# A change to a kernel

A Trainium2 kernel in raw Bass. Each change is traced through the code before it is run; then its result is given, and at the end why.

## The inputs

From the reference program:

~~~python
D_MODEL = 1024
BATCH = 1
SEQ = 256
DEPTH = 2
D_FF = 2816
FFN_HALF = 0.5
DN_HEAD_DIM = 128
DN_HEADS = D_MODEL // 128
DN_WIDTH = DN_HEADS * DN_HEAD_DIM
DN_CONV = 4
DN_CHUNK = 64
SB_HEAD_DIM = 128
SB_HEADS = D_MODEL // 128
SB_WIDTH = SB_HEADS * SB_HEAD_DIM
SB_BLOCK = 128
IN_SIZES = (3 * DN_WIDTH, DN_WIDTH, DN_HEADS, DN_HEADS, SB_WIDTH, SB_WIDTH, SB_WIDTH, D_MODEL, D_MODEL)
N_IN = 4 * DN_WIDTH + 2 * DN_HEADS + 3 * SB_WIDTH + 2 * D_MODEL
RMS_EPS = 1e-6
L2_EPS = 1e-6
HEAD_DIM = 64
MLA_HEADS = 6
MLA_NOPE = 64
MLA_ROPE = 32
MLA_V = 64
MLA_Q_RANK = 256
MLA_KV_RANK = 128
ROPE_THETA = 10000.0
MLA_Q_BLOCK = 128
MOBA_HEADS = 6
MOBA_BLOCK = 256
MOBA_TOPK = 3
MOBA_Q_CHUNK = 32
DIL_PATTERNS = ((128, 1), (512, 4), (2048, 16))
DIL_GROUP_HEADS = 4
DIL_HEADS = DIL_GROUP_HEADS * len(DIL_PATTERNS)
N_ALIBI = DIL_HEADS + MOBA_HEADS
N_BRANCHES = 3
NORM_EPS = 1e-6
NEG_INF = -1e30
MLA_IN = MLA_Q_RANK + MLA_KV_RANK + MLA_ROPE
MLA_OUT = MLA_HEADS * MLA_V
def setup_inputs(seed=0):
    out = dict(first_inputs(seed))
    for name, value in second_inputs(seed + 1).items():
        if name != "x":
            out[name + "_2"] = value
    return out
def setup_inputs(seed=0):
    import zlib
    import numpy as np
    out = dict(_drawn_inputs(seed))
    spreads = {}
    factors = {'ffn1_norm_2': 8.0,
     'mix_norm_2': 8.0,
     'q_norm_2': 8.0,
     'kv_norm_2': 8.0,
     'ffn2_norm_2': 8.0,
     'final_norm_2': 5.171}
    for name, (base, spread) in spreads.items():
        noise = np.random.default_rng([zlib.crc32(name.encode()), seed]).standard_normal(out[name].shape)
        drawn = base * np.exp(spread * noise) if base else spread * noise
        out[name] = jnp.asarray(drawn.astype(out[name].dtype))
    for name, factor in factors.items():
        out[name] = (out[name] * factor).astype(out[name].dtype)
    return out
~~~

## The kernel

This version passes the check below. Parts that the changes do not touch are left out, as marked.

~~~python
from contextlib import ExitStack
import numpy as np
import concourse.bass as bass
from concourse import mybir
F32 = mybir.dt.float32
F32R = mybir.dt.float32r
ACT = mybir.ActivationFunctionType
ALU = mybir.AluOpType
AX = mybir.AxisListType
ds = bass.ds
P = 128
D = 1024
# ... lines 13 to 23 left out
HEADS = 8
# ... lines 25 to 51 left out
    at, where = 0, {}
# ... lines 53 to 115 left out
        self.base, self.loads, self.items, self.before = base, list(loads), items, before
# ... lines 117 to 154 left out
def build(nc, a, consts_dram, out_dram):
    where = const_table()[1]
    ncol = max(b for _, b in where.values())
    with ExitStack() as ctx:
        top = [(nc.sbuf_base + 63) // 64 * 64]
        def put(name, shape, dt=F32, at=None):
            here = top[0] if at is None else at
            t = nc.alloc_sbuf_tensor_at(name, [P] + shape, dt, offset=here)
            size = 4 * int(np.prod(shape))
            if at is None:
                top[0] = (here + size + 63) // 64 * 64
            assert here + size <= nc.sbuf_usable_end, (name, here + size, nc.sbuf_usable_end)
            return t
# ... lines 168 to 189 left out
        beyond = shared + 94208
# ... lines 191 to 207 left out
        C = {k: consts[:, lo:hi] for k, (lo, hi) in where.items()}
        ident, ones = C["ident"], C["ones"]
        bank = [ctx.enter_context(nc.psum_tensor(f"bank{b}", [P, 512], F32)) for b in range(8)]
        pair = [b[:, :].rearrange("p (c t) -> p c t", c=2) for b in bank]
        def sem(name):
            return ctx.enter_context(nc.semaphore(name))
# ... lines 214 to 273 left out
        b4 = [b[:, :].rearrange("p (h n) -> p h n", h=4) for b in bank]
        def tok(c):
            return slice(P * c, P * c + P)
        def bc(ap, n):
            return ap.unsqueeze(2).to_broadcast([P, ap.shape[1], n])
        def over(ap, n):
            return ap.unsqueeze(1).to_broadcast([P, n, ap.shape[1]])
        def rows(w):
            return w.rearrange("(k p) n -> p k n", p=P)
        def cols(w, at, n=256):
# ... lines 284 to 313 left out
        def split_lo(dve, p, j):
            slot, kind = j % RING, p.items[j][0]
            dve.wait_ge(s_hi, p.base + (j + 1))
            dve.tensor_tensor(lo_of(kind, slot), as_loaded(kind, slot),
                              hi_of(kind, slot).bitcast(F32), ALU.subtract).then_inc(s_lo, 1)
        def split_lo_half(dve, p, j, h, done):
# ... lines 320 to 322 left out
            dve.tensor_tensor(w_lo[slot][:, s], raw[slot][:, s], w_hi[slot][:, s].bitcast(F32),
                              ALU.subtract).then_inc(done, 1)
# ... lines 325 to 381 left out
        def bring_gain(sp, p, row):
            sp.lower_val(row.offset * 4)
            sp.wait_ge(s_lo, p.raw_freed(0))
            sp.dma_start(gain[:, :], row.partition_broadcast(P)).then_inc(s_gain, 16)
        def update_dve(dve, q, c, order, done, scale):
# ... lines 387 to 391 left out
            dve.scalar_tensor_tensor(out=x[:, t, half(n)], in0=bank[2 * t + n][:, :], scalar=scale,
                                     in1=x[:, t, half(n)], op0=ALU.mult, op1=ALU.add).then_inc(s_x, 1)
# ... lines 394 to 398 left out
        def gain_dve(dve, q, c, order):
# ... lines 400 to 402 left out
            dve.tensor_tensor(xg[:, c, :], x[:, t, half(n)], gain[:, half(n)], ALU.mult).then_inc(s_xg, 1)
        def first_gain_dve(dve, c):
            t, n = BY_HALVES[c]
            dve.wait_ge(s_xT, c + 1)
            dve.tensor_tensor(b4[2 * t + n], b4[2 * t + n], bc(C["first_gain"][:, 4 * n:4 * n + 4], P),
                              ALU.mult).then_inc(s_x0, 1)
        def low_dve(dve, q, c, order):
            src, hi, lo = turned_x(order, c)
            dve.wait_ge(s_xhi, 4 * q + (c + 1))
            dve.tensor_tensor(lo, src, hi.bitcast(F32), ALU.subtract).then_inc(s_xlo, 1)
# ... lines 413 to 483 left out
        def first_ffn_dve(dve, p, update):
            def low(h, ready, count, done):
                dve.wait_ge(ready, count)
                dve.tensor_tensor(first_rows(w_lo, h), first_rows(raw, h), first_rows(w_hi, h).bitcast(F32),
                                  ALU.subtract).then_inc(done, 1)
            def second_item(h, ready, count, done):
                s = slice(1024 * h, 1024 * h + 1024)
                dve.wait_ge(ready, count)
                dve.tensor_tensor(w_lo[1][:, s], raw[1][:, s], w_hi[1][:, s].bitcast(F32), ALU.subtract).then_inc(done, 1)
            def low_block(k):
                s = slice(512 * k, 512 * k + 512)
                dve.wait_ge(s_first_hi, k + 1)
                dve.tensor_tensor(w_lo[0][:, s], raw[0][:, s], w_hi[0][:, s].bitcast(F32),
                                  ALU.subtract).then_inc(s_first_lo, 1)
# ... lines 498 to 559 left out
        def from_mixer_dve(dve, q, p, update):
# ... lines 561 to 565 left out
            dve.tensor_tensor(first_rows(w_lo, 0), first_rows(raw, 0), first_rows(w_hi, 0).bitcast(F32),
                              ALU.subtract).then_inc(s_late_lo, 1)
# ... lines 568 to 588 left out
        def turn_vecs_pe(pe):
            pe.wait_ge(s_gains, 16 * n_gains)
            for b in range(4):
                n = ROWS1 if b < 2 else ROWS2
                mm = pe.transpose(bank[7][:, P * b:P * b + n], vrows[0:n, b, :], ident[0:n, 0:n])
            mm.then_inc(s_vT, 1)
        def vecs_dve(dve):
            dve.wait_ge(s_vT, 1)
            for b in range(4):
                n = ROWS1 if b < 2 else ROWS2
                ins = dve.tensor_copy(vecs[b // 2][:, b % 2, 0:n], bank[7][:, P * b:P * b + n])
            ins.then_inc(s_vecs, 1)
            dve.wait_ge(s_rest, 16 * n_rest)
            dve.tensor_copy(ident_r[:, :], ident)
# ... lines 603 to 608 stand in the diff
            act.wait_ge(s_x, 4 * q + (c + 1))
            act.activation(squared[:, t, half(n)], x[:, t, half(n)], ACT.Square,
                           accum_out=squares[:, c:c + 1]).then_inc(s_sq, 1)
            act.drain()
        def token_root_act(act, q, t):
            act.wait_ge(s_base, NT * (q // 3) + (t + 1))
            act.activation(root[:, t:t + 1], squares[:, 2 * t + 1:2 * t + 2], ACT.Sqrt, bias=mean_square[:, t:t + 1],
# ... lines 616 to 634 left out
        def mean_square_dve(dve, q, t):
            dve.wait_ge(s_sq, mixers(q) + (2 * t + 1))
            dve.tensor_scalar(mean_square[:, t:t + 1], squares[:, 2 * t:2 * t + 1], 1.0 / D, EPS, ALU.mult,
                              ALU.add).then_inc(s_base, 1)
        def scaled_gain_dve(dve, q, t):
# ... lines 640 to 644 left out
            for n in range(2):
                dve.scalar_tensor_tensor(out=xg[:, 2 * t + n, :], in0=x[:, t, half(n)], scalar=rstd[:, t:t + 1],
                                         in1=gain[:, half(n)], op0=ALU.mult, op1=ALU.mult).then_inc(s_xg, 1)
# ... lines 648 to 746 left out
        def ffn_pe(pe, p, q, f):
            early, rows_first, h0 = f == 0, by_rows(f), turned_before(f)
# ... lines 749 to 925 left out
        def third_sum_pool(pool, gate_w, gate_at, up_w, up_at):
# ... lines 927 to 931 left out
            pool.dma_start(at[:, :, 0, :], cols(gate_w, (u + 1) * 256 + gate_at)[:, lower, :],
                           accum_op=ALU.add).then_inc(s_third, 16)
            pool.dma_start(at[:, :, 1, :], cols(up_w, (u + 1) * 256 + up_at)[:, lower, :],
                           accum_op=ALU.add).then_inc(s_third, 16)
# ... lines 936 to 1039 left out
        def ffn_dve(dve, p, q, f):
            h0 = turned_before(f)
            def lo(kind, u):
# ... lines 1043 to 1048 left out
                dve.tensor_tensor(w_lo[p.slots[j]][:, :], src[:, :], w_hi[p.slots[j]][:, :].bitcast(F32),
                                  ALU.subtract).then_inc(s_lo, 1)
            def hide(u, t, up, gate):
                dve.wait_ge(s_gact, gate_done(f, u, t))
                dve.scalar_tensor_tensor(out=hidden[u % 2][:, t, :], in0=up, scalar=rstd[:, t:t + 1], in1=gate,
                                         op0=ALU.mult, op1=ALU.mult).then_inc(s_hid[t], 1)
            def hide_from_bank(u, t):
                hide(u, t, bank[gate_bank(u) + t][:, 256:512], gate_act[:, t, :])
            def lo_hidden_rows(t):
                dve.wait_ge(s_hhi, h0 + UNITS + t)
                dve.tensor_tensor(hid_lo[0][:, :, tok(t)], pair[6][:, :, tok(t)], hid_hi[0][:, :, tok(t)].bitcast(F32),
                                  ALU.subtract).then_inc(s_hlo, 1)
            def lo_hidden(u):
                par = u % 2
                dve.wait_ge(s_hhi, h0 + u + 1)
                dve.tensor_tensor(hid_lo[par][:, :, :], pair[6 + par], hid_hi[par][:, :, :].bitcast(F32),
                                  ALU.subtract).then_inc(s_hlo, 1)
# ... lines 1066 to 1069 left out
            def sum_t1(u):
# ... lines 1071 to 1075 left out
                dve.tensor_tensor(t14[:, :], b12[:, :], raw[p.raws[j]][:, :], ALU.add).then_inc(s_sums, 1)
            def sum_t2(u):
# ... lines 1078 to 1081 left out
                dve.tensor_tensor(t2[:, :], b22[:, :], t14[:, :], ALU.add).then_inc(s_sums, 1)
            def sum_t3(u):
                dve.tensor_tensor(b12[:, :], b22[:, :], b12[:, :], ALU.add).then_inc(s_sums, 1)
            def sum_t4(u):
# ... lines 1086 to 1088 left out
                dve.tensor_tensor(t14[:, :], t2[:, :], raw[p.raws[j]][:, :], ALU.add).then_inc(s_sums, 1)
# ... lines 1090 to 1093 left out
            def mixed_lo(i):
                dve.wait_ge(s_xsumhi, mixed_count(f, i))
                dve.tensor_tensor(mix_lo[i][:, :, :], mixed[i][:, :, :], mix_hi[i][:, :, :].bitcast(F32),
                                  ALU.subtract).then_inc(s_xsumlo, 1)
# ... lines 1098 to 1155 left out
            def two(u):
# ... lines 1157 to 1165 left out
                dve.tensor_tensor(u2[:, :], bank[4][:, :], p1[:, :], ALU.subtract).then_inc(s_outs, 1)
# ... lines 1167 to 1169 left out
                dve.tensor_tensor(u2[:, :], u2[:, :], bank[5][:, :], ALU.subtract).then_inc(s_outs, 1)
                lo("g0", u + 2)
                used("t3", u)
                dve.tensor_tensor(u3[:, :], bank[4][:, :], p1[:, :], ALU.subtract).then_inc(s_outs, 1)
                dve.wait_ge(s_copied, count(COPIES, f, u, "p5"))
                dve.wait_ge(s_outs, count(OUTS, f, u, "u3"))
                dve.tensor_tensor(p5[:, :], u3[:, :], p5[:, :], ALU.subtract).then_inc(s_outs, 1)
                used("t4", u)
                dve.tensor_tensor(u3[:, :], bank[5][:, :], u3[:, :], ALU.subtract).then_inc(s_outs, 1)
# ... lines 1179 to 1192 left out
        def out_pe(pe, p, j0, ready, count, sizes, second=None):
            first = [sum(sizes[:i]) for i in range(len(sizes))]
            last = len(sizes) - 1
            def part(i, kk, t, n):
# ... lines 1197 to 1204 left out
            for i in range(last - 1):
                item(i)
                for kk in range(sizes[i]):
                    for t in range(NT):
                        for n in range(2):
                            mm = part(i, kk, t, n)
# ... lines 1211 to 1213 left out
            def finish(pe, c, order):
                t, n = order[c]
                for i in (last - 1, last):
                    if c == 0:
                        item(i)
                    for kk in range(sizes[i]):
                        mm = part(i, kk, t, n)
# ... lines 1221 to 1227 left out
        kqT = put("dn_kqT", [2, HEADS, T], at=shared)
        kT, qT = kqT[:, 0, :, :], kqT[:, 1, :, :]
        vT = put("dn_vT", [HEADS, T], at=shared + 16384)
        sq_ = put("sb_qT", [HEADS, T], at=shared + 24576)
        sk_ = put("sb_kT", [HEADS, T], at=shared + 32768)
# ... lines 1233 to 1236 left out
        gate_a = put("gate_a", [NT, D], at=shared)
        conv_acc = [put(f"conv_acc{r}", [2, T], at=shared + 53248 + 2048 * r) for r in range(2)]
        sb_sq = put("sb_squares", [4, P], at=shared + 51200)
        sb_tok = [put(f"sb_tokens{r}", [NT, 256], at=shared + 49152 + 4096 * r) for r in range(2)]
        Mi = put("l_t", [NT, HEADS, P], at=shared + 57344)
        At = put("attn_t", [NT, HEADS, P], at=shared + 65536)
# ... lines 1243 to 1252 stand in the diff
        Ed = put("diag_blocks", [32, 32], at=early)
        Xd = put("diag_inverse", [32, 32], at=early + 4096)
        outer = put("outer", [32 * 32], at=early + 8192)
        XdT = put("diag_inverse_t", [32, 32], at=early + 8192)
        Ti = put("inv", [NT, HEADS, 64], at=early)
        Ui = put("inv_t", [NT, HEADS, P], at=early + 4096)
        w0 = put("w0", [HEADS, P], at=shared + 57344)
        st1 = put("state1", [HEADS, P], at=shared + 61440)
        coupled = qT[:, :, 0:P]
        w1 = qT[:, :, 0:P]
        o_sq = [put(f"o_sq{c}", [HEADS, P], at=shared + 16384 + 4096 * c) for c in range(NT)]
# ... lines 1264 to 1266 left out
        soft_hi = put("soft_hi", [2, 384], F32R, at=beyond + 8832)
        soft_lo = put("soft_lo", [2, 384], F32R, at=beyond)
        tri_r = put("neg_tri_r", [P], F32R, at=beyond + 11904)
        all_r = put("neg_ones_r", [P], F32R, at=beyond + 12416)
        small_at = shared + 89088
        small = {}
        for name, n in (("u", 16), ("absu", 16), ("softp", 16), ("graw", 8), ("gcum", 8), ("key", 8),
                        ("lnss", 8), ("ninv", 8), ("negc", 8), ("kend", 8), ("ssk", 8), ("ssq", 8), ("sso", 8),
                        ("rso", 8), ("alog_e", 8), ("egc", 8)):
            small[name] = put("sm_" + name, [2, n], at=small_at)
# ... lines 1277 to 1284 left out
        l_dram = nc.dram_tensor("l_t_scratch", [P, NT * HEADS, P], F32, kind="Internal").ap()
        t_dram = nc.dram_tensor("inv_scratch", [P, NT * HEADS, 64], F32, kind="Internal").ap()
        u_dram = nc.dram_tensor("inv_t_scratch", [P, NT * HEADS, P], F32, kind="Internal").ap()
        s_read = sem("proj_read_act")
        s_readv = sem("proj_read_dve")
        s_tap = sem("conv_first_tap")
        s_conv = sem("conv_done")
        s_silu = sem("conv_silu")
        s_kqt = sem("kq_turned")
        s_ksq = sem("kq_squares")
        s_kss = sem("kq_sums")
        s_sm_d = sem("gates_dve")
# ... lines 1297 to 1303 stand in the diff
        s_egb = sem("row_decays")
        s_kkq = sem("kk_kq")
        s_la = sem("l_and_attention")
        s_qd = sem("q_decayed")
        s_vt = sem("v_turned")
        s_r = sem("rhs_ready")
        s_zero = sem("scratch_zeroed")
# ... lines 1311 to 1358 left out
        K0, BA0, Q0, V0 = (KINDS1.index(k) for k in ("k", "ba", "q", "v"))
# ... lines 1360 to 1390 left out
        def bring_phase(sp, p, parts, before=None):
# ... lines 1392 to 1429 left out
        def store_l(sp, l, G):
            sp.wait_ge(s_la, l * 4 + (2 * G + 2))
# ... lines 1432 to 1456 left out
        def mixer1_pe(pe, pm, po, q, l):
            pe.wait_ge(s_rest, 16 * n_rest)
            first_tokens(pe, pm, q)
            for j in range(2, N1):
# ... lines 1461 to 1496 left out
                if 2 <= j - K0 <= 5:
                    turn_kq_pe(pe, l, j - K0 - 2)
                if 2 <= j - Q0 <= 5:
                    turn_kq_pe(pe, l, 4 + j - Q0 - 2)
                if j == K0:
                    turn_ba_pe(pe, l)
                if j == K0 + 9:
# ... lines 1504 to 1524 left out
        def turn_kq_pe(pe, l, n):
# ... lines 1526 to 1530 left out
            for c in range(NT):
                for h in range(2):
                    mm = pe.transpose(b4[KQ_BANK[n % 2]][:, 2 * c + h, :], src[:, 2 * i + h, tok(c)], ident)
            mm.then_inc(s_kqt, 1)
        def turn_ba_pe(pe, l):
            wait_read(pe, l, BA0)
            for c in range(NT):
                mm = pe.transpose(bank[6][:, 64 + 32 * c:96 + 32 * c], ba_rows[0:32, tok(c)], ident[0:32, 0:32])
            mm.then_inc(s_bat, 1)
        def delta_gates_pe(pe, l):
            pe.wait_ge(s_sm_d, l * 3 + 2)
# ... lines 1542 to 1555 stand in the diff
            G, c = p // 2, p % 2
            pe.wait_ge(s_silu, l * 12 + (6 if G == 0 else 8))
            if p == 1:
                pe.wait_ge(s_ksq, l * 8 + 8)
            else:
                pe.wait_ge(s_la, l * 4 + (0, 0, 1, 3)[p])
            for h in range(4):
                mm = pe.matmul(key_products(p, h // 2)[:, h % 2], kT[:, 4 * G + h, tok(c)], kqT[:, :, 4 * G + h, tok(c)],
                               start=True, stop=True)
            mm.then_inc(s_kkq, 1)
        def turn_v_pe(pe, l, i):
# ... lines 1567 to 1569 left out
            else:
                pe.wait_ge(s_sm_d, l * 3 + 3)
            for h in range(2):
                for c in range(NT):
                    mm = pe.transpose(b4[6][:, 2 * h + c, :], vT[:, 2 * i + h, tok(c)], ident)
            mm.then_inc(s_vt, 1)
        def turn_sb_pe(pe, l, n):
# ... lines 1577 to 1581 left out
            for h in range(2):
                for t in range(NT):
                    mm = pe.transpose(b4[5][:, 2 * h + t, :], sb_tok[n % 2][:, t, P * h:P * h + P], ident)
# ... lines 1585 to 1587 left out
        def stick_scores_pe(pe, l, r):
# ... lines 1589 to 1593 left out
            for i in range(2):
# ... lines 1595 to 1597 left out
                pe.matmul(b[:, :].rearrange("p (a n) -> p a n", a=4)[:, 0:3:2, :], ident_r[:, :],
                          over(neg_r[:, :], 2), start=True, stop=False, skip_group_check=True)
# ... lines 1600 to 1623 left out
        def delta_pe(pe, l, step):
# ... lines 1625 to 1686 left out
            if step == 11:
                for g in range(2):
                    pe.wait_ge(s_on, l * 2 + (g + 1))
                    for h in range(4 * g, 4 * g + 4):
                        for c in range(NT):
                            mm = pe.transpose(b4[(6, 7, 2, 3)[h // 2]][:, 2 * (h % 2) + c, :],
                                              (zs_first if h < 4 else zs)[:, c, P * h:P * h + P], ident)
# ... lines 1694 to 1707 left out
        def out1_pe(pe, po, l):
            def turned(n):
                for t in range(NT):
                    pe.wait_ge(s_mg, l * 4 + (2 * n + t + 1))
                    for k in range(4):
                        at = 512 * n + P * k
                        mm = pe.transpose(b4[4 + 2 * n + t][:, k, :], gate_b[:, t, at:at + P], ident)
# ... lines 1715 to 1727 left out
        def mixer1_act(act, pm, po, q, l):
            act.wait_ge(s_rest, 16 * n_rest)
            if l == 0:
                act.dma_start(u_dram, zeros[:, :].bitcast(F32).unsqueeze(1).to_broadcast([P, NT * HEADS, P])
# ... lines 1732 to 1738 left out
                act.activation((kT, qT, vT)[j // 4][:, 2 * (j % 4):2 * (j % 4) + 2, :], conv_acc[j % 2][:, :, :],
                               ACT.Silu).then_inc(s_silu, 1)
            for j, (kind, arg) in enumerate(pm.items):
                if 3 <= j - K0 <= 6:
                    kq_squares_act(act, l, j - K0 - 3)
                if 3 <= j - Q0 <= 6:
# ... lines 1745 to 1750 stand in the diff
                    row_decays_act(act, l, (j - SPREAD0 - 1) // 2)
                for r in range(4):
                    if j == SBK[r] + 7:
                        stick_out_act(act, l, r)
                    if j == SBK[r] + 6:
                        stick_weights_act(act, l, r)
# ... lines 1757 to 1784 left out
                elif kind in ("sbq", "sbk"):
# ... lines 1786 to 1788 left out
                    act.activation(sb_sq[:, :, :], b4[bank1(j)], ACT.Square).then_inc(s_sbsq, 1)
# ... lines 1790 to 1799 left out
                if 1 <= j - K0 <= 12:
                    silu(j - K0 - 1)
# ... lines 1802 to 1805 left out
                if j == 8 and l == 0:
                    act.dma_start(t_dram, zeros[:, 0:64].bitcast(F32).unsqueeze(1).to_broadcast([P, NT * HEADS, 64])
# ... lines 1808 to 1815 left out
                if j == LEVEL0 + 9:
                    act.wait_ge(s_oss, l + 1)
                    act.activation(small["sso"][:, :, :], small["rso"][:, :, :], ACT.Sqrt).then_inc(s_oroot, 1)
            out1_act(act, po, l)
        def kq_squares_act(act, l, n):
# ... lines 1821 to 1823 left out
            if n < 4:
                act.activation(k_tokens[:, 2 * n:2 * n + 2, :], b4[KQ_BANK[n % 2]][:, 0:2, :], ACT.Copy)
            act.activation(kq_sq[:, :, :], b4[KQ_BANK[n % 2]], ACT.Square).then_inc(s_ksq, 1)
        def delta_gates_act(act, l):
            act.wait_ge(s_sm_d, l * 3 + 1)
            act.activation(small["absu"][:, :, :], small["u"][:, :, :], ACT.Abs)
            act.activation(small["alog_e"][:, 0:1, :], dta[:, 1, l:l + 1, :], ACT.Exp)
            act.drain()
            act.activation(small["softp"][:, :, :], small["absu"][:, :, :], ACT.Exp, scale=-1.0)
            act.drain()
            act.activation(small["absu"][:, :, :], small["softp"][:, :, :], ACT.Ln, bias=eps_col[:, 2:3])
# ... lines 1835 to 1840 stand in the diff
            act.activation(small["kend"][:, :, :], small["kend"][:, :, :], ACT.Exp).then_inc(s_sm_a, 1)
        def decays_act(act, l, p):
            act.wait_ge(s_dm, l * 4 + (p + 1))
            if p == 0:
                act.activation(small["ninv"][:, :, :], small["ninv"][:, :, :], ACT.Exp, scale=0.5)
            act.activation(De[p % 2][:, :, :], De[p % 2][:, :, :], ACT.Exp).then_inc(s_De, 1)
        def row_decays_act(act, l, G):
            act.wait_ge(s_dm, l * 4 + (2 * G + 2))
            if G:
                act.wait_ge(s_qd, l * 2 + 1)
            act.activation(egb[:, :, :], b4[2], ACT.Exp).then_inc(s_egb, 1)
# ... lines 1852 to 1876 left out
        def delta_act(act, l, step):
            def wait_pe(n):
                act.wait_ge(s_dnp, l * 9 + n)
            def copy(dst, banks, done):
                for i in range(2):
                    ins = act.activation(dst[:, 4 * i:4 * i + 4, :], b4[banks[i]], ACT.Copy)
# ... lines 1883 to 1911 left out
        def out1_act(act, po, l):
            def merged_hi(n):
                for t in range(NT):
                    act.wait_ge(s_mt, l * 4 + (2 * n + t + 1))
                    act.activation(xn_hi[:, 4 * n:4 * n + 4, tok(t)], b4[4 + 2 * n + t], ACT.Copy).then_inc(s_mhi, 1)
# ... lines 1917 to 1924 left out
        def mixer1_dve(dve, pm, po, q, l):
            dve.wait_ge(s_rest, 16 * n_rest)
            for j, (kind, arg) in enumerate(pm.items):
# ... lines 1928 to 1960 left out
                if kind == "b" and arg[1]:
# ... lines 1962 to 1964 left out
                    for t in range(NT):
# ... lines 1966 to 1969 left out
                        dve.tensor_tensor(gate_b[:, t, part_b], bank[t][:, :], gate_b[:, t, part_b],
                                          ALU.mult).then_inc(s_readv, 1)
# ... lines 1972 to 1986 left out
        def conv_dve(dve, l, j):
# ... lines 1988 to 1990 left out
            for back in range(1, 4):
                for c in range(2):
                    ins = dve.scalar_tensor_tensor(
                        out=acc[:, c, back:T], in0=src[:, c, 0:T - back], scalar=conv_weight(l, i, back, c),
                        in1=acc[:, c, back:T], op0=ALU.mult, op1=ALU.add)
# ... lines 1996 to 1998 left out
        def kq_sums_dve(dve, l, n):
            dst = small[("ssk", "ssq")[n // 4]][:, :, 2 * (n % 4):2 * (n % 4) + 2]
            dve.wait_ge(s_ksq, l * 8 + (n + 1))
            dve.tensor_reduce(dst, kq_sq[:, :, :].rearrange("p (c h) n -> p c h n", c=NT), AX.X,
                              ALU.add).then_inc(s_kss, 1)
        def delta_gates_dve(dve, l, j):
            if j == 6:
                ba, turned_ba = small["absu"], bank[6][:, 64:128].rearrange("p (c a h) -> p c a h", c=2, a=2)
# ... lines 2007 to 2009 left out
                dve.tensor_tensor(ba[:, :, :], turned_ba[:, :, 0, :], ba[:, :, :], ALU.add)
                dve.drain()
                dve.tensor_scalar(small["u"][:, :, 0:HEADS], ba[:, :, 0:HEADS], -1.0, None, ALU.mult)
                dve.tensor_tensor(small["u"][:, :, HEADS:2 * HEADS], ba[:, :, HEADS:2 * HEADS],
                                  dta[:, 0, l:l + 1, :].to_broadcast([P, 2, HEADS]), ALU.add).then_inc(s_sm_d, 1)
            if j == 8:
                dve.wait_ge(s_sm_a, l * 2 + 1)
                dve.scalar_tensor_tensor(out=small["softp"][:, :, :], in0=small["u"][:, :, :], scalar=0.0,
# ... lines 2018 to 2030 stand in the diff
                dve.wait_ge(s_sm_p, l + 1)
                dve.tensor_copy(small["gcum"][:, :, :], bank[6][:, 0:16].rearrange("p (c h) -> p c h", c=2))
                dve.drain()
                dve.tensor_tensor(small["key"][:, :, :], small["gcum"][:, :, :], small["lnss"][:, :, :], ALU.add)
# ... lines 2035 to 2040 stand in the diff
        def logs_dve(dve, l, p):
            G, c = p // 2, p % 2
            dve.wait_ge(s_gb, l * 4 + (p + 1))
            if p >= 2:
                dve.wait_ge(s_la, l * 4 + (p - 1))
            for h in range(4):
                ins = dve.scalar_tensor_tensor(out=De[p % 2][:, h, :], in0=b4[2][:, h, :],
                                               scalar=small["key"][:, c, 4 * G + h:4 * G + h + 1], in1=C["decay_mask"],
                                               op0=ALU.subtract, op1=ALU.add)
            ins.then_inc(s_dm, 1)
        def l_and_attention_dve(dve, l, p):
            G, c = p // 2, p % 2
            dve.wait_ge(s_De, l * 4 + (p + 1))
            dve.wait_ge(s_kkq, l * 4 + (p + 1))
            for i in range(2):
                o, h, d = key_products(p, i), slice(4 * G + 2 * i, 4 * G + 2 * i + 2), De[p % 2][:, 2 * i:2 * i + 2, :]
                dve.tensor_tensor(Mi[:, c, h, :], o[:, :, 0, :], d, ALU.mult)
                ins = dve.tensor_tensor(At[:, c, h, :], o[:, :, 1, :], d, ALU.mult)
            ins.then_inc(s_la, 1)
        def rhs_dve(dve, l, i):
            dve.wait_ge(s_vt, l * 4 + (i + 1))
            for h in range(2):
                n = 2 * i + h
                ins = dve.tensor_tensor(vT[:, n, :].rearrange("p (c n) -> p c n", c=NT), b4[6][:, 2 * h:2 * h + 2, :],
                                        bc(small["ninv"][:, :, n], P), ALU.mult)
            ins.then_inc(s_r, 1)
        def sb_sums_dve(dve, l, n):
            dve.wait_ge(s_sbsq, l * 8 + (n + 1))
            dve.tensor_reduce(sb_ss[:, :], sb_sq[:, :, :], AX.X, ALU.add).then_inc(s_sbss, 1)
        def sb_scale_dve(dve, l, j, n):
# ... lines 2071 to 2075 left out
            dve.tensor_tensor(sb_tok[n % 2][:, :, :].rearrange("p t (h n) -> p (t h) n", h=2), b4[bank1(j)],
                              bc(sb_rn[:, :], P), ALU.mult).then_inc(s_readv, 1)
        def sb_ready_dve(dve, l, n):
# ... lines 2079 to 2082 left out
            dve.tensor_scalar(dst, pair[5], vecs[0][:, l, col:col + 1], float(P) ** 0.5 if is_k else 1.0, ALU.mult,
                              ALU.mult).then_inc(s_sbr, 1)
        def stick_softplus_dve(dve, l, r):
            dve.wait_ge(s_ln, l * 4 + (r + 1))
            for i in range(2):
                w = sticks[r % 2][:, i, :]
                dve.scalar_tensor_tensor(out=w, in0=stick_bank(r, i)[:, 0:384], scalar=0.0, in1=w,
                                         op0=ALU.max, op1=ALU.add).then_inc(s_sp, 1)
        def stick_halves_dve(dve, l, r):
            dve.wait_ge(s_sphi, l * 4 + (r + 1))
            dve.tensor_tensor(soft_lo[:, :, :], sticks[r % 2][:, :, :], soft_hi[:, :, :].bitcast(F32),
                              ALU.subtract).then_inc(s_splo, 1)
        def stick_out_dve(dve, l, r):
            for i in range(2):
                h = 2 * r + i
                dve.wait_ge(s_obhi, l * 8 + (h + 1))
                dve.tensor_tensor(ob_lo[:, h, :], stick_bank(r, i)[:, 0:256], ob_hi[:, h, :].bitcast(F32),
                                  ALU.subtract).then_inc(s_oblo, 1)
        def delta_dve(dve, l, step):
            def wait_pe(n):
                dve.wait_ge(s_dnp, l * 9 + n)
            if step == 1:
# ... lines 2105 to 2108 left out
                dve.tensor_scalar(Ui[64:96, :, :, 96:128], out[64:96], -1.0, None, ALU.mult).then_inc(s_dnd, 1)
            if step == 2:
                dve.wait_ge(s_ksq, l * 8 + 4)
                dve.wait_ge(s_sm_a, l * 2 + 2)
                dve.tensor_tensor(k_tokens[:, :, :], k_tokens[:, :, :], bc(small["kend"][:, 0, :], P),
                                  ALU.mult).then_inc(s_dnd, 1)
# ... lines 2115 to 2128 left out
            if step == 8:
# ... lines 2130 to 2134 left out
                dve.scalar_tensor_tensor(out=small["rso"][:, :, :], in0=small["sso"][:, :, :], scalar=1.0 / P,
                                         in1=small["rso"][:, :, :], op0=ALU.mult, op1=ALU.add).then_inc(s_oss, 1)
            if step == 9:
# ... lines 2138 to 2141 left out
                for g in range(2):
                    for h in range(4 * g, 4 * g + 4):
                        for c in range(NT):
                            o = b4[((2, 5), (3, 4))[c][h // 4]][:, h % 4, :]
                            z = (zs_first if h < 4 else zs)[:, c, P * h:P * h + P]
                            ins = dve.scalar_tensor_tensor(out=z, in0=o, scalar=small["rso"][:, c, h:h + 1], in1=z,
                                                           op0=ALU.mult, op1=ALU.mult)
                    ins.then_inc(s_on, 1)
            if step == 11:
                out_gain = vecs[0][:, l, V_DN_OUT:V_DN_OUT + 1]
                for i in range(4):
                    dve.wait_ge(s_oat, l * 2 + (i // 2 + 1))
                    src, s = pair[(6, 7, 2, 3)[i]], slice(2 * i, 2 * i + 2)
                    dve.tensor_scalar(oa_hi[:, s, :], src, out_gain, None, ALU.mult)
                    dve.drain()
                    dve.scalar_tensor_tensor(out=oa_lo[:, s, :], in0=src, scalar=out_gain,
                                             in1=oa_hi[:, s, :].bitcast(F32), op0=ALU.mult,
                                             op1=ALU.subtract).then_inc(s_oalo, 1)
        def out1_dve(dve, pm, po, l):
            def merged(n, t):
# ... lines 2162 to 2165 left out
                dve.tensor_tensor(gate_a[:, t, half(n)], bank[4 + 2 * n + t][:, :], gate_a[:, t, half(n)], ALU.mult)
                dve.drain()
                dve.tensor_tensor(gate_b[:, t, half(n)], gate_a[:, t, half(n)], gate_b[:, t, half(n)],
                                  ALU.add).then_inc(s_mg, 1)
            def merged_lo(n):
                for t in range(NT):
                    dve.wait_ge(s_mhi, l * 4 + (2 * n + t + 1))
                    s = slice(4 * n, 4 * n + 4)
                    dve.tensor_tensor(xn_lo[:, s, tok(t)], b4[4 + 2 * n + t], xn_hi[:, s, tok(t)].bitcast(F32),
                                      ALU.subtract).then_inc(s_mlo, 1)
# ... lines 2176 to 2183 left out
            merged(1, 1)
            split_lo(dve, po, 5)
            split_lo(dve, po, 6)
            merged_lo(1)
            split_lo(dve, po, 7)
            split_lo(dve, po, 8)
            def update(dve, q, c, order):
# ... lines 2191 to 2205 stand in the diff
                qd = qT[:, 4 * G:4 * G + 4, tok(1)]
                pool.tensor_tensor(qd, qd, egb[:, :, :], ALU.mult).then_inc(s_qd, 1)
            solve_pool(pool, l)
        def solve_pool(pool, l):
            n = 64
            flat = Xd[0:n, :, :].rearrange("p i c -> p (i c)")
            pool.wait_ge(s_gb, l * 4 + 4)
# ... lines 2213 to 2218 left out
            for j in range(31):
# ... lines 2220 to 2222 left out
                pool.tensor_tensor(t, Ed[0:n, j, j + 1:32].unsqueeze(2).to_broadcast([n, m, k]),
                                   Xd[0:n, j, 0:k].unsqueeze(1).to_broadcast([n, m, k]), ALU.mult)
                pool.drain()
                ins = pool.tensor_tensor(below, below, t, ALU.subtract)
# ... lines 2227 to 2243 left out
        S = put("scores", [3, 384], at=shared + 79872)
# ... lines 2245 to 2254 left out
        lsq_hi = put("latent_sq_hi", [2, T], F32R, at=beyond)
        lsq_lo = put("latent_sq_lo", [2, T], F32R, at=beyond + 2048)
# ... lines 2257 to 2261 left out
        part = [put(f"part{i}", [512], at=shared + 55296 + 2048 * i) for i in range(6)]
# ... lines 2263 to 2423 left out
        def transposes_pe(pe, l, n):
            pe.wait_ge(s_D, l * 16 + (n + 1))
            pe.transpose(turned_tile(8), S[:, 2, 2 * P:3 * P], ident).then_inc(s_E8, 1)
# ... lines 2427 to 2475 left out
        def out_lo_dve(dve, l, n):
# ... lines 2477 to 2479 left out
            dve.tensor_tensor(lo[:, i, :], bank[7][:, 0:T], hi[:, i, :].bitcast(F32), ALU.subtract).then_inc(s_L, 1)
# ... lines 2481 to 2511 left out
        def mixer2_pe(pe, pm, po, q, l):
            first_tokens(pe, pm, q)
            for j, (kind, _) in enumerate(MIX2):
# ... lines 2515 to 2557 left out
                if j == CKV + 2:
                    pe.wait_ge(s_lsqlo, l + 1)
                    pe.matmul(pair[5], ones_r[:, :], lsq_hi[:, :, :], start=True, stop=False)
                    pe.matmul(pair[5], ones_r[:, :], lsq_lo[:, :, :], start=False, stop=True).then_inc(s_lss, 1)
# ... lines 2562 to 2706 left out
        def mixer2_dve(dve, pm, po, q, l):
            for j, (kind, _) in enumerate(MIX2):
# ... lines 2709 to 2743 left out
                if j == CKV + 4:
                    dve.wait_ge(s_lhi, l + 1)
                    dve.tensor_tensor(c_lo[:, :, :], latent[:, :, :], c_hi[:, :, :].bitcast(F32),
                                      ALU.subtract).then_inc(s_llo, 1)
            return out2_dve(dve, po, l)
        def latent_squares_dve(dve, l):
# ... lines 2750 to 2754 left out
            dve.tensor_tensor(lsq_lo[:, :, :], lsq[:, 1:3, :], lsq_hi[:, :, :].bitcast(F32),
                              ALU.subtract).then_inc(s_lsqlo, 1)
# ... lines 2757 to 2773 left out
        def key_copies_dve(dve, l):
            dve.wait_ge(s_upr, l * 8 + 6)
            dve.tensor_copy(km[64:96, :, :], kr[64:96, :].unsqueeze(1).to_broadcast([32, 6, T])).then_inc(s_rope, 1)
# ... lines 2777 to 2816 left out
        def out2_act(act, po, l):
            def merged_hi(n):
                for t in range(NT):
                    act.wait_ge(s2_mt, l * 4 + (2 * n + t + 1))
                    act.activation(xn_hi[:, 4 * n:4 * n + 4, tok(t)], b4[TURNED_BANK[n] + t], ACT.Copy).then_inc(s2_mhi, 1)
# ... lines 2822 to 2830 left out
        def out2_dve(dve, po, l):
# ... lines 2832 to 2841 left out
            def merged(n, t):
# ... lines 2843 to 2851 left out
                dve.tensor_tensor(merged2[:, t, half(n)], part[3 * t][:, :], part[3 * t + 2][:, :],
                                  ALU.add).then_inc(s2_mg, 1)
            def merged_lo(n):
                for t in range(NT):
                    dve.wait_ge(s2_mhi, l * 4 + (2 * n + t + 1))
                    s = slice(4 * n, 4 * n + 4)
                    dve.tensor_tensor(xn_lo[:, s, tok(t)], b4[TURNED_BANK[n] + t], xn_hi[:, s, tok(t)].bitcast(F32),
                                      ALU.subtract).then_inc(s2_mlo, 1)
# ... lines 2860 to 2979 left out
        def _(dve):
# ... lines 2981 to 3015 left out
            dve.tensor_scalar(xg[:, 1, :], xg[:, 1, :], rstd[:, 0:1], None, ALU.mult).then_inc(s_y, 1)
# ... lines 3017 to 3019 left out
            dve.scalar_tensor_tensor(out=xg[:, 3, :], in0=x[:, 1, half(1)], scalar=rstd[:, 1:2], in1=gain[:, half(1)],
                                     op0=ALU.mult, op1=ALU.mult).then_inc(s_y, 1)
# ... lines 3022 to 3041 left out
~~~

## The check

Each version is built for the chip and then run in the instruction-level simulator with its race detector on. The run must end, and the outputs must be finite and agree with the reference within bounds. A version can fail by a data race, a semaphore race, a deadlock, NaN or inf, wrong values, a read of memory that it has not written, or a refusal by the build. The simulator fills memory that was never written with NaN and refuses most reads of bytes that still belong to an earlier tile.

## Change 1, to the kernel above

~~~diff
--- before.py
+++ after.py
@@ -603,6 +603,7 @@
             dve.tensor_copy(tri_r[:, :], C["neg_tri"])
             dve.tensor_copy(all_r[:, :], C["neg_ones"])
             dve.tensor_copy(ones_r[:, :], ones)
+            dve.tensor_tensor(pick[:, :], ident[:, 0:16], ident[:, 32:48], ALU.add)
             dve.tensor_copy(neg_r[:, :], C["sb_neg"]).then_inc(s_masks, 1)
         def chunk_square_act(act, q, c):
             t, n = BY_ROWS[c]
@@ -1243,10 +1244,8 @@
         early = shared + 73728
         De = [put(f"decay{r}", [4, P], at=early + 2048 * r) for r in range(2)]
         egb = put("decay_rows", [4, P], at=early + 4096)
-        gt_hi = [put(f"log_rows{r}_hi", [4, P], F32R, at=early + 6144 + 2048 * r) for r in range(2)]
-        gt_lo = [put(f"log_rows{r}_lo", [4, P], F32R, at=beyond + 2048 * r) for r in range(2)]
-        graw_hi = put("sm_graw_hi", [2, 8], F32R, at=beyond + 4096)
-        graw_lo = put("sm_graw_lo", [2, 8], F32R, at=beyond + 4160)
+        log_rows = put("log_rows", [P], F32R, at=early + 6144)
+        pick = put("pick_row", [16], F32R, at=beyond + 4096)
         ones_r = put("ones_r", [P], F32R, at=beyond + 4224)
         k_tokens = put("dn_k_tokens", [HEADS, P], at=beyond + 4736)
         kq_sq = put("kq_squares", [4, P], at=early + 10240)
@@ -1297,7 +1296,10 @@
         s_sm_a = sem("gates_act")
         s_sm_p = sem("gates_pe")
         s_bat = sem("ba_turned")
-        s_gt = sem("log_rows")
+        s_rows = sem("log_rows_pe")
+        s_rowsclear = sem("log_rows_cleared")
+        s_rowshi = sem("log_rows_hi")
+        s_rowslo = sem("log_rows_lo")
         s_gb = sem("rows_spread")
         s_dm = sem("decay_logs")
         s_De = sem("decays")
@@ -1542,14 +1544,21 @@
             g = small["graw"][:, :, :]
             pe.matmul(bank[6][:, 0:16], C["triu"], g, start=True, stop=True)
             pe.matmul(bank[6][:, 16:32], ones, g, start=True, stop=True).then_inc(s_sm_p, 1)
+            pe.matmul(bank[6][0:16, 128:256], g.rearrange("p c h -> p (c h)"), C["triu"], start=True,
+                      stop=True).then_inc(s_rows, 1)
         def spread_pe(pe, l, p):
-            pe.wait_ge(s_gt, l * 4 + (p + 1))
+            if p == 0:
+                pe.wait_ge(s_rowslo, l + 1)
             if p:
                 pe.wait_ge(s_dm, l * 4 + p)
             if p == 2:
                 pe.wait_ge(s_egb, l * 2 + 1)
-            pe.matmul(b4[2], ones_r[:, :], gt_hi[p % 2][:, :, :], start=True, stop=False)
-            pe.matmul(b4[2], ones_r[:, :], gt_lo[p % 2][:, :, :], start=False, stop=True).then_inc(s_gb, 1)
+            G, c = p // 2, p % 2
+            for h in range(4):
+                row = 8 * c + 4 * G + h
+                mm = pe.matmul(b4[2][:, h, :], pick[0:48, row:row + 1].to_broadcast([48, P]), log_rows[0:48, :],
+                               start=True, stop=True)
+            mm.then_inc(s_gb, 1)
         def key_products(p, i):
             return bank[(5, 7)[i] if p == 1 else 3 + i][:, :].rearrange("p (h a n) -> p h a n", h=2, a=2)
         def products_pe(pe, l, p):
@@ -1745,6 +1754,8 @@
                     kq_squares_act(act, l, 4 + j - Q0 - 3)
                 if j == GATES_ACT:
                     delta_gates_act(act, l)
+                if j == K0 + 10:
+                    log_rows_act(act, l)
                 if j == K0 + 13:
                     delta_decays_act(act, l)
                 if j - SPREAD0 - 1 in (1, 3):
@@ -1835,6 +1846,10 @@
             act.wait_ge(s_kss, l * 8 + 4)
             act.activation(small["ninv"][:, :, :], small["ssk"][:, :, :], ACT.Ln,
                            bias=eps_col[:, 0:1]).then_inc(s_sm_a, 1)
+        def log_rows_act(act, l):
+            act.wait_ge(s_rows, l + 1)
+            act.wait_ge(s_rowsclear, l + 1)
+            act.activation(log_rows[0:16, :], bank[6][0:16, 128:256], ACT.Copy).then_inc(s_rowshi, 1)
         def delta_decays_act(act, l):
             act.wait_ge(s_sm_d, l * 3 + 3)
             act.activation(small["egc"][:, :, :], small["gcum"][:, :, :], ACT.Exp)
@@ -2018,13 +2033,8 @@
                                          in1=small["absu"][:, :, :], op0=ALU.max, op1=ALU.add)
                 dve.drain()
                 dve.scalar_tensor_tensor(out=small["graw"][:, :, :], in0=small["softp"][:, :, HEADS:2 * HEADS],
-                                         scalar=-1.0, in1=small["alog_e"][:, 0:1, :].to_broadcast([P, 2, HEADS]),
-                                         op0=ALU.mult, op1=ALU.mult)
-                dve.drain()
-                dve.tensor_copy(graw_hi[:, :, :], small["graw"][:, :, :])
-                dve.drain()
-                dve.tensor_tensor(graw_lo[:, :, :], small["graw"][:, :, :], graw_hi[:, :, :].bitcast(F32),
-                                  ALU.subtract).then_inc(s_sm_d, 1)
+                                               scalar=-1.0, in1=small["alog_e"][:, 0:1, :].to_broadcast([P, 2, HEADS]),
+                                               op0=ALU.mult, op1=ALU.mult).then_inc(s_sm_d, 1)
                 dve.tensor_tensor(small["lnss"][:, :, :], small["ninv"][:, :, :], small["softp"][:, :, 0:HEADS],
                                   ALU.add)
             if j == 10:
@@ -2035,6 +2045,9 @@
                 dve.drain()
                 dve.tensor_tensor(small["kend"][:, :, :], bank[6][:, 16:32].rearrange("p (c h) -> p c h", c=2),
                                   small["key"][:, :, :], ALU.subtract).then_inc(s_sm_d, 1)
+                dve.wait_ge(s_rowshi, l + 1)
+                dve.tensor_tensor(log_rows[32:48, :], bank[6][0:16, 128:256], log_rows[0:16, :].bitcast(F32),
+                                  ALU.subtract).then_inc(s_rowslo, 1)
             if j == 14:
                 dve.wait_ge(s_sm_a, l * 2 + 2)
                 dve.tensor_scalar(small["negc"][:, :, :], small["egc"][:, :, :], -1.0, None, ALU.mult)
@@ -2191,15 +2204,8 @@
                 update_dve(dve, q, c, order, po.base + (len(OUT1) + START), 1.0)
             return update
         def mixer1_pool(pool, l):
-            for p in range(4):
-                G, c = p // 2, p % 2
-                pool.wait_ge(s_sm_d, l * 3 + 2)
-                if p >= 2:
-                    pool.wait_ge(s_gb, l * 4 + (p - 1))
-                for part, g in ((gt_hi, graw_hi), (gt_lo, graw_lo)):
-                    ins = pool.tensor_tensor(part[p % 2][:, :, :], over(C["triu"], 4),
-                                             bc(g[:, c, 4 * G:4 * G + 4].bitcast(F32), P), ALU.mult)
-                ins.then_inc(s_gt, 1)
+            pool.wait_ge(s_sm_d, l * 3 + 2)
+            pool.memset(log_rows[0:64, :].bitcast(F32), 0.0).then_inc(s_rowsclear, 1)
             for G in range(2):
                 pool.wait_ge(s_egb, l * 2 + (G + 1))
                 pool.wait_ge(s_kkq, l * 4 + (2 * G + 2))
~~~

### Trace

1. Hunks in order.
 - `vecs_dve`: a DVE add builds `pick` [128,16] from `ident` columns 0:16 and 32:48.
 - Buffers: `gt_hi`, `gt_lo`, `graw_hi` and `graw_lo` go. `log_rows` [P] F32R sits at early+6144 (512 bytes) and `pick` at beyond+4096 (64 bytes).
 - Semaphores: `s_gt` goes; `s_rows`, `s_rowsclear`, `s_rowshi` and `s_rowslo` come.
 - `delta_gates_pe`: a third matmul writes `bank[6][0:16, 128:256]`.
 - `spread_pe`: four matmuls with K=48 into `b4[2]` replace two accumulating ones.
 - ACT: `log_rows_act` runs at K0+10.
 - DVE: the high/low split of graw goes, and a low half is written to `log_rows[32:48]`.
 - Pool: eight multiplies per layer become one memset.

2. Arithmetic. Is the row the right cumulative sum? The old spread gave sum_p triu[p,t]·g[p]. The new matmul has lhsT = g [128,16] and rhs = triu [128,128], so out[r,t] = sum_p g[p,r]·triu[p,t], the same sum. Row r = 8c + head, and `row = 8 * c + 4 * G + h` picks it: p=0 gives rows 0..3, p=1 rows 8..11, p=3 rows 12..15.

3. Selection. `pick[k,r]` is 1 at k=r and, from `ident[:, 32:48]`, at k=32+r. Rows 16..31 are zero in both slices. With lhsT `pick[0:48, row]` repeated over 128 columns, each output partition gets hi[row]+lo[row]. Zero times NaN in rows 16..31 would be NaN, but the memset of `log_rows[0:64]` precedes ACT's write through `act.wait_ge(s_rowsclear, l + 1)`. ACT increments `s_rowshi`, DVE waits for it and increments `s_rowslo`, and PE p=0 waits for that. The clear is therefore ordered before the matmul, again in layer 1.

4. Precision. ACT rounds to F32R, DVE subtracts the rounded value from the bank, and both halves enter the matmul. `pick` holds exact ones. The old code split g before the product and the new code splits the sum, so it is of the same quality or better.

5. Group flags. Each head has `start=True, stop=True` on its own 128 columns of bank 2. A start clears bits and not data, and nothing accumulates later, so the four results stand. The three bank 6 groups are likewise single matmuls. Output columns number 128, within one bank.

6. Operand rules. `log_rows[32:48]` starts at partition 32, while its inputs start at 0, one in PSUM and one in SBUF. The rule on two SBUF inputs in different quadrants does not apply, since only one input is in SBUF. At most one input is in PSUM, as required. Pool's memset touches only SBUF. The stationary operand has a later step of 0, which the access-pattern form can carry; the partition step is one row. The output at PSUM partitions 0:16 starts on column tile 0.

7. `pick` before its first read. DVE writes it in `vecs_dve`, before the later DVE instruction that increments `s_rowslo`; PE reads after waiting for that. DVE is strict FIFO with drains in between. Does another buffer cover it between layers? `soft_lo` ends at beyond+3072, `lsq_lo` at beyond+4096, and `ones_r` begins at beyond+4224. The printed neighbours leave the 64 bytes free. Some placements are left out.

8. `log_rows` neighbours: early+6144..6656. `egb` ends at early+6144. `Xd` (early+4096..8192) overlaps, yet `solve_pool` opens with `pool.wait_ge(s_gb, l * 4 + 4)`, after the last spread matmul. The memset waits for the same `s_sm_d` value as the first old write there, so earlier owners are ordered as before.

9. `s_sm_d` count: j=6 gives one, the graw write the second, kend the third; the waits 3l+1, 3l+2 and 3l+3 remain right. The increment now sits on graw itself, which PE reads. `lnss` reads `softp` and `ninv`, and `softp` is drained beforehand. Pool's removed waits on `s_gb` guarded only the gt buffers; the new buffer is never rewritten between spreads, so nothing needs them.

10. Bank 6 between engines. `s_sm_p` is raised by the second matmul, so DVE may read `bank[6][:, 0:16]` while PE writes columns 128:256, and ACT may read those columns beside DVE. The bytes are disjoint, but on silicon the Trainium skill's PSUM page calls two engines in one bank and quadrant a collision. Does the check count it? `lo_hidden_rows(t)` waits for `h0 + UNITS + t`, so DVE may read `pair[6]` at tok(0) once t=0's high half is done, with no printed order against the other engines' work on tok(1) of that bank. That suggests column-disjoint sharing of a bank is tolerated, though the producer lines are not printed. This stays a risk.

11. Overwriting the rows. `turn_v_pe` fills all of bank 6, and a printed branch waits only for `s_sm_d` 3l+3, which now fires before the low-half read. The call site is left out. `rhs_dve` reads `ninv` after ACT's p=0 exponential but waits only for `s_vt`, so its order rests on surrounding phases; v turning then plausibly follows spread p=0, where PE has waited for `s_rowslo`. Not proven by printed lines.

12. Deadlock. PE issues the rows at K0+9, and Pool's clear needs only 3l+2. ACT at K0+10 first runs its q squares and then the copy; DVE's j=10 step waits for `s_rowshi`. ACT up to K0+10 needs convolutions and square sums that DVE would have to issue before that step. `silu` at K0+9 is number 8, an earlier convolution. The placement of `kq_sums_dve` is left out, so no cycle is shown.

13. Earlier contents of columns 128:256: PE reaches the third matmul after `s_sm_d` 3l+2, which follows DVE's earlier work and, through `s_sm_a`, ACT's. Old readers are finished.

14. Weighing: the arithmetic, counts, clears and overlaps close. The riskiest new access is the read of `bank[6][0:16, 128:256]` beside other use of bank 6; `pe.wait_ge(s_rowslo, l + 1)` closes it for anything PE issues after spread p=0. A race there is the leading alternative, then a cycle through `s_rowshi`. A pass is the forecast.

Verdict before the run: it passes the check (chance of passing: 72 in 100).

### Result

The version failed with a data race.

~~~text
PsumBankConflict: PSUM bank conflict (core 0): DVE READ(bank6) and the earlier Activation READ(bank6) both use PSUM bank 6, partitions 0-31, and nothing orders them: the earlier instruction is Activation instruction #180 and engine DVE is only synchronized with Activation instructions through #179.
Prior Instruction I-16943 : ACT Activation wait:S[log_rows_cleared]>=1 out=[dt.float32r@log_rows_127_set:[[128, 16], [1, 128]]] in=[dt.float32@bank6_set+128:[[512, 16], [1, 128]], 0, 1, 0] func=ActivationFunctionType.Copy  update:S[log_rows_hi]++1
Current Instruction I-20608 : DVE TensorCopy wait:S[gates_pe]>=1 out=[dt.float32@sm_gcum_154_set:[[16, 128], [1, 16]]] in=[dt.float32@bank6_set:[[512, 128], [1, 16]]] 
~~~

## Trying a fix

Step 10 left this as a risk: ACT #180 (I-16943) copies bank 6 columns 128:256, while DVE I-20608 copies `bank[6][:, 0:16]` after only `gates_pe` >= 1. Disjoint columns still conflict in partitions 0-31. DVE must wait for `s_rowshi` first; finishing the low half before `s_sm_d` closes step 11's overwrite.

~~~diff
--- before.py
+++ after.py
@@ -2040,4 +2040,7 @@
             if j == 10:
                 dve.wait_ge(s_sm_p, l + 1)
+                dve.wait_ge(s_rowshi, l + 1)
+                dve.tensor_tensor(log_rows[32:48, :], bank[6][0:16, 128:256], log_rows[0:16, :].bitcast(F32),
+                                  ALU.subtract).then_inc(s_rowslo, 1)
                 dve.tensor_copy(small["gcum"][:, :, :], bank[6][:, 0:16].rearrange("p (c h) -> p c h", c=2))
                 dve.drain()
@@ -2046,7 +2049,4 @@
                 dve.tensor_tensor(small["kend"][:, :, :], bank[6][:, 16:32].rearrange("p (c h) -> p c h", c=2),
                                   small["key"][:, :, :], ALU.subtract).then_inc(s_sm_d, 1)
-                dve.wait_ge(s_rowshi, l + 1)
-                dve.tensor_tensor(log_rows[32:48, :], bank[6][0:16, 128:256], log_rows[0:16, :].bitcast(F32),
-                                  ALU.subtract).then_inc(s_rowslo, 1)
             if j == 14:
                 dve.wait_ge(s_sm_a, l * 2 + 2)
~~~

`s_rowshi` follows ACT's read, which follows the third matmul through `s_rows`, so both DVE reads of bank 6 come after PE and ACT. The low half now precedes the third `s_sm_d` increment, which also covers it for `turn_v_pe`. No count or space changes. DVE already waited for `s_rowshi` in this step, and the three skipped instructions release nothing printed before `log_rows_act`. A hidden fault, such as a left-out owner of the bytes of `pick`, remains the main risk. Chance of passing: 80 in 100.

The patched version passed the check.

The run confirms that the bank conflict is gone and that the earlier wait brings no deadlock; the patched version was not run on a chip. The patch cures the fault and keeps the whole change. "Both DVE reads of bank 6" is false: three follow the wait, on columns 128:256, 0:16 and 16:32. DVE gives up overlap of its gcum, key and kend work with ACT's copy. Moving the low half ahead of `s_sm_d` was not tested alone. Its cover for `turn_v_pe` is shown only for the branch that waits for `s_sm_d`; the condition, the other branch and the call site are left out.

## Why change 1 failed

The Trainium skill's PSUM page gives the rule: two engines must not access one bank and 32-partition quadrant together, reads included. Before the change both matmuls of `delta_gates_pe` preceded the `s_sm_p` increment, and ACT had no rows copy. The third matmul beside DVE's read was a second such pair, not named by the message. On a chip, that page measured colliding ScalarE and VectorE reads returning mostly wrong data.

The trace in hindsight. Step 10 saw the very pair, "ACT may read those columns beside DVE", and knew the bank-and-quadrant rule. It then played the pair down because `lo_hidden_rows(t)` "suggests column-disjoint sharing of a bank is tolerated". That inference had no printed support: the producers there are not shown, so an order between those accesses may stand in lines left out.

Step 14 kept a race as the leading alternative, yet forecast a pass and named `pe.wait_ge(s_rowslo, l + 1)` as the closing line. That wait orders PE's later work and does nothing between ACT's copy and DVE's gcum read.

The printed lines were enough: ACT waits on `s_rows` and `s_rowsclear`, DVE on `s_sm_p`, and `s_rowshi` is awaited only after the kend read. The PE half of step 10, the third matmul beside DVE's read, was likewise seen and let go. The patched version orders both pairs.

Step 7 holds on the order of `pick`: it reaches PE through a later DVE increment, and printed `dve.drain()` lines stand between its write and that increment.

To carry over. When a change gives a second engine an access to a PSUM bank, or adds a matmul after the one whose semaphore releases a reader, list every access to that bank and quadrant and find an order by semaphores, direct or through another engine, between each pair on different engines, whatever the columns and even for two reads.
